# A change to a kernel

A Trainium2 kernel in raw Bass. Each change is traced through the code before it is run; then its result is given, and at the end why.

## The inputs

From the reference program:

~~~python
D_MODEL = 1024
BATCH = 1
SEQ = 512
DEPTH = 2
GLA_HEADS = 4
GLA_DK = 64
GLA_DV = 128
GLA_GATE_RANK = 16
GLA_GATE_TEMP = 16.0
GLA_CHUNK = 64
NSA_HEADS = 8
NSA_KV_GROUPS = 2
NSA_HPG = NSA_HEADS // NSA_KV_GROUPS
NSA_DH = 64
NSA_CMP_BLOCK = 32
NSA_CMP_STRIDE = 16
NSA_CMP_HIDDEN = 128
NSA_SEL_BLOCK = 64
NSA_TOPN = 16
NSA_WINDOW = 512
NSA_QBLOCK = 128
NSA_BRANCHES = 3
SGU_WIDTH = 2 * D_MODEL
SGU_GROUPS = 8
SGU_CHUNK = 128
FFN_HIDDEN = 4 * D_MODEL
NORM_EPS = 1e-6
NEG_BIG = -1e30
POS_BIG = 1e30
EVEN_PROJ_SIZES = (GLA_HEADS * GLA_DK, GLA_HEADS * GLA_DK, GLA_HEADS * GLA_DV, GLA_GATE_RANK, GLA_HEADS * GLA_DV, NSA_HEADS * NSA_DH, NSA_KV_GROUPS * NSA_DH, NSA_KV_GROUPS * NSA_DH, NSA_KV_GROUPS * NSA_DH, NSA_KV_GROUPS * NSA_DH, NSA_KV_GROUPS * NSA_DH, NSA_KV_GROUPS * NSA_DH, NSA_HEADS * NSA_BRANCHES)
EVEN_PROJ_WIDTH = sum(EVEN_PROJ_SIZES)
EVEN_MIX_WIDTH = GLA_HEADS * GLA_DV + NSA_HEADS * NSA_DH
DEPTH_2 = 1
GRID_W = 64
HEAD_DIM = 64
def setup_inputs(seed=0):
    out = dict(first_inputs(seed))
    for name, value in second_inputs(seed + 1).items():
        if name != "x":
            out[name + "_2"] = value
    return out
def setup_inputs(seed=0):
    import zlib
    import numpy as np
    out = dict(_drawn_inputs(seed))
    spreads = {}
    factors = {'nsa_gate_b': 4.689,
     'o_ln_g': 3.8,
     'o_ln_b': 22.564,
     'ln0_b_2': 2.8,
     'b_in_2': 8.0,
     'na_rpb_2': 42.814,
     'swa_sink_2': 64.0,
     'b_out_2': 3.355,
     'ln1_b_2': 2.782,
     'b_ff1_2': 6.871,
     'b_ff2_2': 3.332,
     'ln2_b_2': 2.795}
    for name, (base, spread) in spreads.items():
        noise = np.random.default_rng([zlib.crc32(name.encode()), seed]).standard_normal(out[name].shape)
        drawn = base * np.exp(spread * noise) if base else spread * noise
        out[name] = jnp.asarray(drawn.astype(out[name].dtype))
    for name, factor in factors.items():
        out[name] = (out[name] * factor).astype(out[name].dtype)
    return out
~~~

## The kernel

This version passes the check below. Parts that the changes do not touch are left out, as marked.

~~~python
from contextlib import ExitStack
import numpy as np
import concourse.bass as bass
from concourse import mybir
F32 = mybir.dt.float32
F32R = mybir.dt.float32r
BF16 = mybir.dt.bfloat16
ACT = mybir.ActivationFunctionType
ALU = mybir.AluOpType
AX = mybir.AxisListType
P = 128
T = 512
# ... lines 13 to 32 left out
STAGES = [("mix0_in", 23), ("mix0_gla", 4), ("mix0_nsa", 4), ("ffn0", 64), ("sgu_in", 32), ("sgu_out", 16), ("ffn1", 64),
          ("mix2_in", 18), ("mix2_gate", 16), ("mix2_branch", 8),
          ("mix2_out", 8), ("ffn2", 64)]
# ... lines 36 to 109 left out
LED = ("mix0_in", "ffn0", "ffn1", "mix2_in", "ffn2")
# ... lines 111 to 122 left out
TAIL_AT = {"ffn0": 4, "sgu_out": 6, "ffn1": 7, "mix2_out": 9, "ffn2": 11}
# ... lines 124 to 169 left out
def build(nc, stream, x, vec, con, rope, cmp_pos, cmp_w1, cmp_w2, gate_w, w_s, b_s, rpb, mask, out, stop=None):
    with ExitStack() as ctx:
# ... lines 172 to 299 left out
        def pe_free_bank(pe, bank, n, more=0):
# ... lines 301 to 307 left out
        def pe_panel(pe, n, operand, ready=None, more=0, free_more=0, blocks=range(KC), bank=None, free=True,
                     last=True, start=True, stop=True, split=True, looped=False):
            if free:
                pe_free(pe, n, free_more)
            if split:
# ... lines 313 to 315 left out
            for i, k in enumerate(blocks):
                if ready is not None:
                    pe.wait_ge(ready[0], ready[1] + k + 1)
# ... lines 319 to 359 left out
        STEPS = ([("rs", 0), ("step", 0), ("out", 0), ("step", 1), ("step", 2), ("out", 1), ("step", 3),
                  ("out", 2), ("out", 3), ("step", 4), ("step", 5), ("split", 2), ("step", 6), ("split", 3),
                  ("step", 7), ("last", 0), ("split", 4)],
                 [("rs", 1)] + [("step", k) for k in range(8)] + [("last", 1), ("split", 5), ("split", 6)])
        def tail_base(name):
            return BASE[name] + dict(STAGES)[name] - 4, TAIL_AT[name]
        def pe_tail(pe, name, operand, after, inside=lambda s, q, k: None):
# ... lines 367 to 387 left out
        def pe_quad(pe, name, ready, after):
            n0 = BASE[name]
            for s in range(2):
                for k in range(KC):
# ... lines 392 to 396 left out
                    hi_ready, lo_ready = ready(s, k)
# ... lines 398 to 427 left out
        def quad_out(eng, name, c):
            if c < 3:
                eng.wait_ge(sem("quad_done"), 3 * LED.index(name) + c + 1)
# ... lines 431 to 438 left out
        def dve_tail(dve, name, s, p, dst):
            n0, t0 = tail_base(name)
            if s == 0:
                dve.wait_ge(sem("tail_a"), t0 + p + 1)
            else:
                dve.wait_ge(panel_done, n0 + 2 * p + 2)
            src = ps[p if s else 4 + p][:, :].rearrange("p (c t) -> p c t", c=2)
            two = dst[:, 4 + 2 * p:6 + 2 * p, half(s)]
            ins = nc.vector.tensor_tensor(two, two, src, ALU.add)
            if s == 0:
                ins.then_inc(sem("tail_out"), 1)
            else:
                ins.then_inc(taken["dve"], 2)
# ... lines 452 to 517 left out
                        dve_post_add(dve, r, s, i)
                        if i >= 1:
                            lo(s, i - 1)
                    elif what == "last":
                        lo(s, KC - 1)
                    elif what == "out":
                        out(1, i)
                    else:
                        dve_split(dve, BASE[name] + i - AHEAD)
        def act_boundary(act, r, name, g_pre, square):
            def hi(s, k):
                act.wait_ge(sem("h_ready"), 16 * r + 8 * s + k + 1)
                nc.scalar.activation(xa[:, k, 0, half(s)], h[:, k, half(s)], ACT.Copy, scale=col("norm_g", g_pre * KC + k))\
                    .then_inc(sem("pre_hi"), 1)
            def split(q):
                act_split(act, BASE[name] + q - AHEAD)
            split(0)
            split(1)
            for q in range(4):
                square(0, q)
            act_post_sd(act, r, 0)
            hi(0, 0)
            square(1, 0)
            hi(0, 1)
            hi(0, 2)
            square(1, 1)
            hi(0, 3)
            square(1, 2)
            square(1, 3)
            split(2)
            hi(0, 4)
            hi(0, 5)
            act_post_sd(act, r, 1)
            split(3)
            hi(0, 6)
            hi(0, 7)
            split(4)
            for k in range(KC):
                hi(1, k)
            split(5)
            split(6)
        def pre_ready(name):
            return lambda s, k: tuple((sem(part), PRE_AT[name] + 8 * s + k + 1) for part in ("pre_hi", "pre_lo"))
        def dve_pre_lo(dve, g, k):
            dve.wait_ge(sem("pre_hi"), k + 1)
            nc.vector.scalar_tensor_tensor(out=xa[:, k, 1], in0=h[:, k], scalar=col("norm_g", g * KC + k),
                                           in1=xa[:, k, 0].bitcast(F32), op0=ALU.mult, op1=ALU.subtract)\
                .then_inc(sem("pre_lo"), 1)
        def act_pre(act, g, k):
            nc.scalar.activation(xa[:, k, 0], h[:, k], ACT.Copy, scale=col("norm_g", g * KC + k))\
                .then_inc(sem("pre_hi"), 1)
        def dve_squares(dve, i, beside):
            for k in range(1, KC):
                dve.wait_ge(sem("sq_ready"), 8 * i + k + 1)
                if k > 1:
                    dve.wait_ge(sem("sq_summed"), 8 * i + k)
                nc.vector.tensor_tensor(part[:, :], sq[:, 0] if k == 1 else part[:, :], sq[:, k % 2], ALU.add)\
                    .then_inc(sem("sq_summed"), 2 if k == 1 else 1)
                beside(k)
        def act_items(act, name, dst, src, n=KC, first=0):
            for k in range(n):
                act_item(act, ITEM[name] + k, dst[:, first + k], src(ITEM[name] + k))
        def pool_items(pool, name, dst, src, n=KC, first=0):
            for k in range(n):
                pool_item(pool, ITEM[name] + k, dst[:, first + k], src(ITEM[name] + k))
        def tile(i):
            return xf[:, i % 4]
        def pool_mean_full(pool, m, src, ready):
            for k in range(1, 4):
                pool.wait_ge(*ready(k))
                if k > 1:
                    pool.wait_ge(sem("mean_part"), MEAN_PART[m] + k - 1)
                nc.gpsimd.tensor_tensor(part[:, :], src[:, 0] if k == 1 else part[:, :], src[:, k], ALU.add)\
                    .then_inc(sem("mean_part"), 1)
# ... lines 592 to 597 stand in the diff
                mm = nc.tensor.matmul(ps[2 - 2 * s][:, half(s)], mean_w, src[:, k, half(s)], start=(m == 0 and k == 0),
                                      stop=k == KC - 1)
            mm.then_inc(sem("mean_summed"), 1)
        def dve_centre(dve, m, s, k, src):
            if k == 0:
                dve.wait_ge(sem("mean_summed"), 2 * m + s + 1)
            nc.vector.tensor_tensor(h[:, k, half(s)], src[:, k, half(s)], ps[2 - 2 * s][:, half(s)], ALU.subtract)\
                .then_inc(sem("centred"), 1)
        def pool_base_sum(pool):
            pool.wait_ge(sem("h_ready"), 48)
            for k in range(1, KC):
                if k > 1:
                    pool.wait_ge(sem("base_sum"), k - 1)
                nc.gpsimd.tensor_tensor(spare[:, :], h[:, 0] if k == 1 else spare[:, :], h[:, k], ALU.add)\
                    .then_inc(sem("base_sum"), 1)
        def pe_base_mean(pe):
            pe.wait_ge(sem("base_sum"), KC - 1)
            nc.tensor.matmul(ps[5][:, :], mean_w, spare[:, :], start=True, stop=True).then_inc(sem("base_mean"), 1)
        def dve_base_centre(dve, k):
            dve.wait_ge(sem("base_mean"), 1)
            dve.wait_ge(sem("sq_ready"), 8 * 2 + KC)
            nc.vector.tensor_tensor(h[:, k], h[:, k], ps[5][:, :], ALU.subtract).then_inc(sem("base_centred"), 1)
        def acc_final(s, k):
            n0, t0 = tail_base("ffn1")
            if k < 4:
                return taken["dve"], READS["dve"][n0 - 4 + k + 1]
            if s == 0:
                return sem("tail_out"), t0 + k // 2 - 1
            return taken["dve"], READS["dve"][n0 + 2 * (k // 2) - 2]
        def pe_gain_mean(pe, s, blocks):
            if blocks[0] == 4:
                pe.wait_ge(sem("gain"), 1)
                pe.wait_ge(*acc_final(s, 4))
                pe.wait_ge(sem("gain_part"), 7)
                nc.tensor.matmul(ps[2 - 2 * s][:, half(s)], mean_w, spare[:, half(s)], start=True, stop=False)
            for k in blocks:
                pe.wait_ge(*acc_final(s, k))
                mm = nc.tensor.matmul(ps[2 - 2 * s][:, half(s)], stat[:, GAIN, k:k + 1].to_broadcast([P, P]),
                                      acc[:, k, half(s)], start=False, stop=k == KC - 1)
                if k == KC - 1:
                    mm.then_inc(sem("mean_summed"), 1)
        def pool_gain_part(pool, k):
            pool.wait_ge(*acc_final(0, k))
            gain = col("norm_g", 7 * KC + k).to_broadcast([P, T])
            if k == 0:
                pool.wait_ge(sem("base_mean"), 1)
                nc.gpsimd.tensor_tensor(spare[:, :], acc[:, 0], gain, ALU.mult).then_inc(sem("gain_part"), 1)
                return
            pool.wait_ge(sem("gain_part"), 2 * k - 1)
            nc.gpsimd.tensor_tensor(gained[:, :], acc[:, k], gain, ALU.mult).then_inc(sem("gain_part"), 1)
            pool.wait_ge(sem("gain_part"), 2 * k)
            nc.gpsimd.tensor_tensor(spare[:, :], spare[:, :], gained[:, :], ALU.add).then_inc(sem("gain_part"), 1)
        def act_scale_sd(act, s):
            act.wait_ge(sem("post_summed"), 2 * 3 + s + 1)
            nc.scalar.activation(rs[:, half(s)], ps[6 + s][:, half(s)], ACT.Sqrt).then_inc(sem("post_sd"), 1)
            act.wait_ge(sem("post_sd"), 2 * 3 + s + 1)
            nc.scalar.activation(lneps[:, half(s)], rs[:, half(s)], ACT.Square, scale=ROOT8_LN).then_inc(sem("eps_sq"), 1)
        def dve_gain(dve, s, k):
            if k == 0:
                dve.wait_ge(sem("mean_summed"), s + 1)
            dve.wait_ge(sem("post_sq"), 8 * 3 + (k + 1 if k < 4 else 4 + 2 * s + k // 2 - 1))
            nc.vector.scalar_tensor_tensor(out=acc[:, k, half(s)], in0=acc[:, k, half(s)], scalar=col("norm_g", 7 * KC + k),
                                           in1=ps[2 - 2 * s][:, half(s)], op0=ALU.mult, op1=ALU.subtract)\
                .then_inc(sem("gained"), 1)
        def dve_base_scale(dve, s, k):
            if k == 0:
                dve.wait_ge(sem("post_sd"), 2 * 3 + s + 1)
                dve.wait_ge(sem("base_centred"), KC)
            nc.vector.tensor_tensor(h[:, k, half(s)], h[:, k, half(s)], rs[:, half(s)], ALU.mult)\
                .then_inc(sem("base_scaled"), 1)
        def dve_join(dve, s, k):
            dve.wait_ge(sem("base_scaled"), 8 * s + k + 1)
            dve.wait_ge(sem("gained"), 8 * s + k + 1)
            nc.vector.tensor_tensor(h[:, k, half(s)], h[:, k, half(s)], acc[:, k, half(s)], ALU.add)\
# ... lines 672 to 710 left out
        FFNS = ("ffn0", "ffn1", "ffn2")
        def pe_ffn(pe, s, ready, after, squares=None, tail=None, inside=lambda s, q, k: None):
            base = BASE[s]
            u0 = 4 * KC * FFNS.index(s)
            pe_quad(pe, s, ready, after)
# ... lines 716 to 737 left out
        def act_ffn(act, s, bias=None, r=None, squares=None):
            base = BASE[s]
            u0 = 4 * KC * FFNS.index(s)
# ... lines 741 to 753 left out
            for j in range(2 * KC):
# ... lines 755 to 757 left out
                if s == "ffn2" and j < KC:
# ... lines 759 to 782 left out
        def dve_ffn(dve, s):
            base = BASE[s]
            u0 = 4 * KC * FFNS.index(s)
# ... lines 786 to 792 left out
            def gather(g, j):
# ... lines 794 to 796 left out
                if g is first and s != "ffn2":
# ... lines 798 to 1119 left out
        def _(pool):
# ... lines 1121 to 1222 left out
            pool_ln(2, "ffn2", acc, False)
        @block.tensor
        def _(pe):
# ... lines 1226 to 1429 left out
            def beside_nsa(i):
# ... lines 1431 to 1456 left out
                if i in OUT_AT:
                    cmp_output(OUT_AT.index(i))
# ... lines 1459 to 1594 left out
                        pe.wait_ge(lo_done, n + 1)
                    for k in range(KC):
                        for w, xx in ((0, 0), (0, 1), (1, 0)):
                            mm = nc.tensor.matmul(ps[0 if s else 4][:, half(c)].rearrange("p (t d) -> p t d", t=2),
                                                  ring[:, SLOT[n], w, k * P:(k + 1) * P], y_block(KC * i + k, xx, 2 * s, 2),
                                                  start=(i == 0 and k == 0 and w == 0 and xx == 0),
                                                  stop=(i == 1 and k == KC - 1 and w == 1))
                    if s == 1:
                        mm.then_inc(panel_done, 1)
                        if q == 0:
                            pe_post(pe, 2, 0)
                    elif q == 3:
                        mm.then_inc(sem("tail_a"), 1)
            def tail3(s, q):
                if (s, q) == (0, 3):
                    pe_gain_mean(pe, 0, (4, 5))
                if (s, q) == (1, 0):
                    pe_post(pe, 3, 0)
            def inside3(s, q, k):
                if (s, q, k) == (1, 0, 3):
                    pe_gain_mean(pe, 0, (6, 7))
            pe_ffn(pe, "ffn1", pre_ready("ffn1"), sums(2)[1], 2, tail3, inside3)
            pe_var(pe, 0, 0, lnsq)
            pe_gain_mean(pe, 1, range(4, KC))
            pe_post(pe, 3, 1)
            def quad0(s, k):
                if s == 0 and k in (5, 6):
                    pe_var(pe, 0, 1, lnsq, range(4 * k - 20, 4 * k - 16))
            pe_quad(pe, "mix2_in", ln_ready(0), quad0)
            for i in range(5, 12):
                n = M2 + i
                pe_panel(pe, n, xa)
                if n - 1 in VT:
                    pe_value(pe, n - 1)
            pe_blocks(pe, M2 + 12, range(0, 2), xa)
            pe_value(pe, M2 + 11)
            G2 = BASE["mix2_gate"]
            def beside_na(i):
                if i == 1:
                    pe.wait_ge(sem("v_done"), 10)
                if i < NA_UNITS:
                    pe_blocks(pe, M2 + 12, [b for b in blocks_beside(i, 6, NA_UNITS) if b >= 2], xa)
                elif i < NA_UNITS + SWA_UNITS:
                    pe_blocks(pe, G2, blocks_beside(i - NA_UNITS, 12, SWA_UNITS), xa)
                for c in range(6):
                    if NA_END[c] + 1 != i:
                        continue
                    if c == 5:
                        pe.wait_ge(sem("rope_out"), 5)
                        pe_value(pe, M2 + 17)
                        continue
                    pe.wait_ge(taken["act"], READS["act"][M2 + 13 + c])
                    if c >= 1:
                        pe.wait_ge(sem("rope_out"), c)
                    nc.tensor.matmul(ps[3][:, :], cons[:, CON["rot"]:CON["rot"] + P], rtmp[:, c % 2],
                                     start=True, stop=True).then_inc(sem("rope_turn"), 1)
                if i == NA_UNITS - 1:
                    pe.wait_ge(sem("rope_out"), 5)
                if i == NA_UNITS + 1:
                    pe.wait_ge(sem("v_done"), 15)
            pe_attention(pe, U_NA, NU, (a_p, a_pt), beside_na)
            for j in range(12, 16):
                pe_panel(pe, G2 + j, xa)
            for c in range(KC):
                n = BASE["mix2_branch"] + c
                pe_panel(pe, n, xb, (sem("o_lo"), 0) if c == 0 else None, blocks=range(4), last=False)
                if c >= 2:
                    pe.wait_ge(sem("branch_taken"), c - 1)
                pe_panel(pe, n, xb, (sem("o_lo"), 0) if c == 0 else None, blocks=range(4, 8), free=False,
                         bank=ps[6 + c % 2])
            for k in range(4):
                pe_panel(pe, BASE["mix2_out"] + k, xs, item_ready("mixed") if k == 0 else None)
            def pe_ln(m, name, src):
                n0, t0 = tail_base(name)
# ... lines 1669 to 1675 stand in the diff
                        pe_mean(pe, m, 1, src, lambda i: (taken["dve"], READS["dve"][n0 + 2 * (i // 2) - 2]))
                    if s == 0 and k == 5:
                        pe_var(pe, m, 1, xfh)
                return tail, quad
            tail, quad = pe_ln(1, "mix2_out", h)
            pe_tail(pe, "mix2_out", xs, tail)
            pe_ffn(pe, "ffn2", ln_ready(1), quad, None, pe_ln(2, "ffn2", acc)[0])
            pe_mean(pe, 2, 1, acc, lambda k: (taken["dve"], READS["dve"][BASE["ffn2"] + 60 + 2 * (k // 2) - 2]))
            pe_var(pe, 2, 1, xfh)
        @block.scalar
        def _(act):
            chain = Chain(act, "act_chain")
            act.wait_ge(sem("warm"), 1)
            nc.scalar.activation(rs[:, 0:2], spare[:, 0:2], ACT.Copy)
            act.wait_ge(sem("first_in"), 16)
            nc.scalar.activation(ring[:, 0, 0, 0:T], raw[:, 0, 1, 0:T], ACT.Copy).then_inc(sem("first_hi"), 1)
            act.wait_ge(sem("vecs_in"), 16)
            for k in range(KC):
                if k in (2, 4, 6):
                    act_split(act, k // 2 - AHEAD)
                act.wait_ge(sem(f"x_in{k}"), 16)
                act_pre(act, 0, k)
                if k == 0:
                    act.wait_ge(landed[0], 16)
                    nc.scalar.activation(ring[:, 0, 0, T:2 * T], raw[:, 0, 1, T:2 * T], ACT.Copy).then_inc(hi_done, 1)
            for k in range(KC):
                act_square(act, 0, k, h[:, k])
            act_split(act, M0 + 1)
            nc.scalar.activation(rs[:, 0:2], spare[:, 0:2], ACT.Sqrt)
            act.wait_ge(sem("cons_in"), 16)
            act.wait_ge(sem("x_summed"), 1)
            nc.scalar.activation(stat[:, 15, 0:TB], ps[2][:, 0:TB], ACT.Sqrt, bias=con_col("eps6"))
            nc.scalar.activation(ps[7][:, :], ps[7][:, :], ACT.Sqrt, bias=con_col("eps6")).then_inc(sem("pre_sd"), 1)
            def copy_out(n, dst, func=ACT.Copy, **kw):
                act.wait_ge(panel_done, n + 1)
                return nc.scalar.activation(dst, ps[BANK[n]][:, :], func, **kw).then_inc(taken["act"], 1)
            def gla_gates(p):
                act.wait_ge(sem("gla_gate"), p + 1)
                chain(nc.scalar.activation(g_b[:, p], ps[4 + p][:, :], ACT.Identity, bias=col("gla_b", p)))
                chain(nc.scalar.activation(g_t[:, p], g_b[:, p], ACT.Abs))
            def gla_logs():
                for p in range(2):
                    chain(nc.scalar.activation(g_t[:, p], g_t[:, p], ACT.Exp, scale=-1.0))
                for p in range(2):
                    nc.scalar.activation(g_t[:, p], g_t[:, p], ACT.Ln, bias=con_col("one")).then_inc(sem("gla_ln"), 1)
            def gla_exps(p):
                act.wait_ge(sem("gla_cum"), p + 1)
                nc.scalar.activation(xf[:, 2 + p], g_b[:, p], ACT.Exp)
                nc.scalar.activation(xf[:, p], g_b[:, p], ACT.Exp, scale=-1.0)
                act.wait_ge(sem("gla_diff"), p + 1)
                nc.scalar.activation(g_t[:, p], g_t[:, p], ACT.Exp).then_inc(sem("gla_exp"), 1)
            def gla_keys_out(p):
                act.wait_ge(sem("gla_zero"), 1)
                act.wait_ge(sem("gla_kturn"), p + 1)
                for odd in range(2):
                    r = slice(HD * odd, HD * odd + HD)
                    nc.scalar.activation(g_ke[r, p, :, odd], ps[4 + p][r, :].rearrange("p (t d) -> p t d", t=TB),
                                         ACT.Copy).then_inc(sem("gla_ke"), 1)
            def gla_scores_out(hd):
                act.wait_ge(sem("gla_scores"), hd + 1)
                for odd in range(2):
                    r = slice(HD * odd, HD * odd + HD)
                    src = ps[4 + hd][r, :].rearrange("p (t d) -> p t d", t=TB)[:, :, HD * odd:HD * odd + HD]
                    nc.scalar.activation(g_at[r, hd, :, HD * odd:HD * odd + HD], src, ACT.Copy)\
                        .then_inc(sem("gla_scores_out"), 1)
            def gla_out(t):
                for odd in range(2):
                    bank = ps[(6 if t % 2 else 4) + odd]
                    act.wait_ge(sem("gla_out"), 2 * t + odd + 1)
                    dst = g_o[:, t].rearrange("p (q o d) -> p q o d", q=2, o=2)[:, :, odd]
                    nc.scalar.activation(dst, bank[:, 0:256].rearrange("p (q d) -> p q d", q=2), ACT.Copy)\
                        .then_inc(sem("gla_out_taken"), 1)
            for i in range(21):
                n = M0 + i
# ... lines 1750 to 1930 left out
            def split_to(name, q):
                act_split(act, BASE[name] + q - AHEAD)
            split_to("mix2_in", 0)
            split_to("mix2_in", 1)
# ... lines 1935 to 1940 left out
            split_to("mix2_in", 2)
            act_post_square(act, 3, "ffn1", 1, 1)
            split_to("mix2_in", 3)
            act_var_sd(act, 0, 0)
            for k in range(KC):
                act_ln_out(act, 0, 0, k, "ln0_b")
                if k == 1:
                    act_scale_sd(act, 1)
            for k in range(KC):
                act_var_square(act, 0, 1, k, lnsq)
            split_to("mix2_in", 4)
            act_var_sd(act, 0, 1)
            for k in range(KC):
                act_ln_out(act, 0, 1, k, "ln0_b")
            for q in (5, 6):
                split_to("mix2_in", q)
            for i in range(12):
                n = M2 + i
                if i >= 4:
                    act_split(act, n)
                b = col("b_in", i)
                if i < 4:
                    quad_out(act, "mix2_in", i)
                    nc.scalar.activation(by_piece(a_q[:, i]), by_row(ps[BANK[n]][:, :]), ACT.Identity,
                                         bias=bqa[:, i:i + 1], scale=HD ** -0.5).then_inc(taken["act"], 1)
                elif i < 8:
                    act.wait_ge(panel_done, n + 1)
                    for q in range(2):
                        dst = a_k[:, i - 4].rearrange("p (q e r c) -> p q r e c", q=2, e=4, r=NA_ROWS)[:, q]
                        keys = ps[BANK[n]][:, :].rearrange("p (r e q c) -> p q r e c", r=NA_ROWS, e=4, q=2)[:, q]
                        ins = nc.scalar.activation(dst, keys, ACT.Identity, bias=b)
                    ins.then_inc(taken["act"], 1)
                else:
                    act_value(act, n, b)
            def beside(i, first, count, take):
                units = NA_UNITS if count == 6 else SWA_UNITS
                if 0 <= i < units:
                    for b in blocks_beside(i, count, units):
                        if b % KC == 0 and take is None:
                            act_split(act, first + b // KC)
                        if b % KC == KC - 1 and take is not None:
                            take(b // KC)
            def split_na(i):
                beside(i, M2 + 12, 6, None)
                beside(i - NA_UNITS, BASE["mix2_gate"], 12, None)
            def take_swa(c):
                b = col("b_in", 12 + c)
                if c == 5:
                    act_value(act, M2 + 17, b)
                    return
                if c >= 2:
                    act.wait_ge(sem("rope_out"), c - 1)
                copy_out(M2 + 12 + c, rtmp[:, c % 2], ACT.Identity, bias=b)
            def take_gate(j):
                copy_out(BASE["mix2_gate"] + j, sig[:, j], ACT.Identity, bias=col("b_in", 18 + KC * (j % 2) + j // 2))
            def sigmoid(j):
                act.wait_ge(taken["act"], READS["act"][BASE["mix2_gate"] + j + 1])
                nc.scalar.activation(sig[:, j], sig[:, j], ACT.Sigmoid).then_inc(sem("sig_ready"), 1)
            def beside_na(i):
                beside(i, M2 + 12, 6, take_swa)
                beside(i - NA_UNITS, BASE["mix2_gate"], 12, take_gate)
            act_table(ACT.Exp)
            act_attention(act, U_NA, NU, (a_p, a_pt), split_na, beside_na, out_heads)
            act_table(ACT.Sigmoid)
            for j in range(12, 16):
                act_split(act, BASE["mix2_gate"] + j)
                take_gate(j)
                sigmoid(j - 12)
            for c in range(KC):
                act_split(act, BASE["mix2_branch"] + c)
                for j in range(2 * c + 4, min(2 * c + 6, 2 * KC)):
                    sigmoid(j)
                act_item(act, ITEM["mixed"] + c, xs[:, c], tile(ITEM["mixed"] + c))
            act_table(ACT.Sqrt)
            for k in range(5):
                act_split(act, BASE["mix2_out"] + k)
            split_to("ffn2", 0)
# ... lines 2018 to 2028 stand in the diff
            act_var_sd(act, 1, 1)
            for k in range(KC):
                act_ln_out(act, 1, 1, k, "ln1_b")
            for q in (5, 6):
                split_to("ffn2", q)
            act_ffn(act, "ffn2", "b_ff1")
            for s in range(2):
                for k in range(KC):
                    act_var_square(act, 2, s, k, xfh)
                act_var_sd(act, 2, s)
                for k in range(KC):
                    act.wait_ge(sem("normed"), 16 * 2 + 8 * s + k + 1)
                    nc.scalar.activation(h[:, k, half(s)], h[:, k, half(s)], ACT.Identity, bias=col("ln2_b", k))\
                        .then_inc(sem("y_ready"), 1)
        @block.vector
        def _(dve):
            chain = Chain(dve, "dve_chain")
            nc.vector.memset(spare[:, :], 1.0).then_inc(sem("warm"), 1)
            dve.wait_ge(sem("first_hi"), 1)
            nc.vector.tensor_tensor(ring[:, 0, 1, 0:T], raw[:, 0, 1, 0:T], ring[:, 0, 0, 0:T].bitcast(F32),
                                    ALU.subtract).then_inc(sem("first_lo"), 1)
            dve.wait_ge(sem("vecs_in"), 16)
            for k in range(KC):
                dve_pre_lo(dve, 0, k)
                if k == 0:
                    dve.wait_ge(hi_done, 1)
                    nc.vector.tensor_tensor(ring[:, 0, 1, T:2 * T], raw[:, 0, 1, T:2 * T], ring[:, 0, 0, T:2 * T].bitcast(F32),
                                            ALU.subtract).then_inc(lo_done, 1)
                if k in (1, 3, 5):
                    dve_split(dve, k // 2 + 1 - AHEAD)
            dve_squares(dve, 0, lambda k: None)
            dve_split(dve, M0 + 1)
            nc.vector.tensor_scalar(stat[:, 8, 4:12], vecs[:, VEC["sink"]:VEC["sink"] + 8], -1.0, None, ALU.mult)
            chain(nc.vector.tensor_scalar(bqa[:, :], vecs[:, VEC["b_in"]:VEC["b_in"] + 4], HD ** -0.5, None,
                                          ALU.mult))
            dve.wait_ge(sem("cons_in"), 16)
            dve.wait_ge(sem("pre_sd"), 1)
            nc.vector.reciprocal(stat[:, 15, TB:2 * TB], stat[:, 15, 0:TB])
            chain(nc.vector.reciprocal(rs[:, :], ps[7][:, :]))
            def gla_decay(p):
                dve.wait_ge(sem("gla_ln"), p + 1)
                chain(nc.vector.scalar_tensor_tensor(out=g_b[:, p], in0=g_b[:, p], scalar=0.0, in1=g_t[:, p],
                                                     op0=ALU.min, op1=ALU.subtract))
                chain(nc.vector.tensor_scalar(g_t[:, p], g_b[:, p], 1.0 / 16.0, None, ALU.mult))
                nc.vector.tensor_tensor_scan(g_b[:, p], cons[:, CON["scan"]:CON["scan"] + T], g_t[:, p], 0.0,
                                             ALU.mult, ALU.add).then_inc(sem("gla_cum"), 1)
                dve.wait_ge(sem("gla_cum"), p + 1)
                bc = g_b[:, p].rearrange("p (c i) -> p c i", i=GLA_CHUNK)
                nc.vector.tensor_tensor(g_t[:, p].rearrange("p (c i) -> p c i", i=GLA_CHUNK),
                                        bc[:, :, GLA_CHUNK - 1:GLA_CHUNK].to_broadcast([P, 2 * TB, GLA_CHUNK]), bc,
                                        ALU.subtract).then_inc(sem("gla_diff"), 1)
            def gla_scale(p):
                dve.wait_ge(sem("gla_exp"), p + 1)
                dve.wait_ge(taken["dve"], 5)
                nc.vector.tensor_tensor(g_t[:, p], g_t[:, p], g_k[:, p], ALU.mult).then_inc(sem("gla_kend"), 1)
                nc.vector.tensor_copy(stat[:, 2 + p, 0:8], xf[:, 2 + p, GLA_CHUNK - 1::GLA_CHUNK])
                dve.wait_ge(sem("gla_kend"), p + 1)
                nc.vector.tensor_tensor(g_q[:, p], g_q[:, p], xf[:, 2 + p], ALU.mult)
                nc.vector.tensor_tensor(g_k[:, p], g_k[:, p], xf[:, p], ALU.mult).then_inc(sem("gla_kt"), 1)
            def gla_step(c):
                dve.wait_ge(sem("gla_ds"), c + 1)
                if c == 0:
                    nc.vector.memset(g_s[:, 0], 0.0)
                    dve.wait_ge(sem("gla_kt"), 2)
                else:
                    dve.wait_ge(sem("gla_state"), c)
                for p in range(2):
                    for odd in range(2):
                        r = slice(HD * odd, HD * odd + HD)
                        src = ps[4 + c % 2][r, (2 * p + odd) * P:(2 * p + odd + 1) * P]
                        if c == 0:
                            ins = nc.vector.tensor_copy(g_s[r, 1, p], src)
                        else:
# ... lines 2102 to 2274 left out
            def beside_nsa(i):
# ... lines 2276 to 2289 left out
                if i in OUT_AT:
                    cmp_add(OUT_AT.index(i))
# ... lines 2292 to 2335 left out
            def out_tail(name):
                return lambda s, q: dve_tail(dve, name, s, q // 2, acc) if q % 2 else None
# ... lines 2338 to 2432 left out
            def split_to(name, q):
                dve_split(dve, BASE[name] + q - AHEAD)
# ... lines 2435 to 2440 left out
            split_to("mix2_in", 0)
            split_to("mix2_in", 1)
            for p in range(2):
                dve_tail(dve, "ffn1", 0, p, acc)
# ... lines 2445 to 2447 left out
            dve_tail(dve, "ffn1", 1, 0, acc)
            dve_tail(dve, "ffn1", 1, 1, acc)
            split_to("mix2_in", 2)
            split_to("mix2_in", 3)
# ... lines 2452 to 2458 left out
            split_to("mix2_in", 4)
# ... lines 2460 to 2462 left out
            for q in (5, 6):
                split_to("mix2_in", q)
            def rope_out(c):
                dve.wait_ge(sem("rope_turn"), c + 1)
                s = HD ** -0.5 if c < 4 else 1.0
                nc.vector.scalar_tensor_tensor(out=rtmp2[0][:, :], in0=rtmp[:, c % 2], scalar=s, in1=ropes[:, 0],
                                               op0=ALU.mult, op1=ALU.mult)
                chain(nc.vector.scalar_tensor_tensor(out=rtmp2[1][:, :], in0=ps[3][:, :], scalar=s,
                                                     in1=ropes[:, 1], op0=ALU.mult, op1=ALU.mult))
                dst = w_q[:, c] if c < 4 else w_k[:, 0]
                nc.vector.tensor_tensor(dst, rtmp2[0][:, :], rtmp2[1][:, :], ALU.add).then_inc(sem("rope_out"), 1)
                dve.wait_ge(sem("rope_out"), c + 1)
            for i in range(4, 12):
                n = M2 + i
                dve_split(dve, n)
                if n - 1 in VT:
                    dve_value(dve, n - 1, a_v[:, :, (i - 9) * P:(i - 8) * P])
            dve_value(dve, M2 + 11, a_v[:, :, 3 * P:4 * P])
            def beside(i, first, count):
                units = NA_UNITS if count == 6 else SWA_UNITS
                if 0 <= i < units:
                    for b in blocks_beside(i, count, units):
                        if b % KC == 0:
                            dve_split(dve, first + b // KC)
            def beside_na(i):
                beside(i, M2 + 12, 6)
                beside(i - NA_UNITS, BASE["mix2_gate"], 12)
                for c in range(6):
                    if NA_END[c] + 1 != i:
                        continue
                    if c == 0:
                        dve.wait_ge(sem("pool_in2"), 32)
                    if c < 5:
                        rope_out(c)
                    else:
                        dve_value(dve, M2 + 17, w_v[:, :, :])
            def mix_values(i):
                if i in (0, 1):
                    dve.wait_ge(sem("v_done"), 10)
                    nc.vector.tensor_copy(a_vm[0:64, i], a_v[0:64, 2 + i]).then_inc(sem("v_done"), 1)
                    nc.vector.tensor_copy(a_vm[64:P, i], a_v[64:P, i]).then_inc(sem("v_done"), 1)
            dve_attention(dve, chain, U_NA, NU, (a_p, a_pt), mix_values, beside_na, out_heads)
            for j in range(12, 16):
                dve_split(dve, BASE["mix2_gate"] + j)
            for k in range(KC):
                nc.vector.tensor_scalar(h[:, k], h[:, k], ALPHA, col("b_out", k), ALU.mult, ALU.add)\
                    .then_inc(sem("h_scaled"), 1)
            for c in range(KC):
                n = BASE["mix2_branch"] + c
                i = ITEM["mixed"] + c
                dve_split(dve, n)
                dve.wait_ge(panel_done, n + 1)
                dve.wait_ge(sem("sig_ready"), 2 * c + 2)
                xf_free(dve, i)
                nc.vector.tensor_tensor(sig[:, 2 * c], sig[:, 2 * c], ps[BANK[n]][:, :], ALU.mult)\
                    .then_inc(taken["dve"], 1)
                chain(nc.vector.tensor_tensor(sig[:, 2 * c + 1], sig[:, 2 * c + 1], ps[6 + c % 2][:, :], ALU.mult))
                nc.vector.tensor_tensor(xf[:, i % 4], sig[:, 2 * c], sig[:, 2 * c + 1], ALU.add)\
                    .then_inc(sem("xf_ready"), 1)
                dve.sem_inc(sem("branch_taken"), 1)
            dve.wait_ge(sem("h_scaled"), KC)
            B = BASE["mix2_out"]
            for k in range(4):
                dve_split(dve, B + k)
                dve.wait_ge(panel_done, B + k + 1)
                nc.vector.tensor_tensor(h[:, k], h[:, k], ps[BANK[B + k]][:, :], ALU.add).then_inc(taken["dve"], 1)
            dve_split(dve, B + 4)
            def dve_ln(m, name, src, g, following=None):
                def split(q):
                    if following is not None:
                        split_to(following, q)
                split(0)
                split(1)
                for p in range(2):
# ... lines 2537 to 2553 stand in the diff
                    dve_norm(dve, m, 1, k, g)
                if following is not None:
                    for q in (5, 6):
                        split(q)
            dve_ln(1, "mix2_out", h, "ln1_g", "ffn2")
            dve_ffn(dve, "ffn2")
            dve_ln(2, "ffn2", acc, "ln2_g")
def packed(inputs):
    f = {k: np.asarray(v) for k, v in inputs.items()}
    def panels(w, cols=None):
        w = w if cols is None else w[:, cols]
        n = w.shape[1] // P
        return w.reshape(KC, P, n, P).transpose(2, 1, 0, 3).reshape(n, P, KC * P)
    def halves(w):
        return w.reshape(4, P, 4, 2, P).transpose(2, 1, 3, 0, 4).reshape(4, P, KC * P)
    def paired(first):
        hd = np.arange(8 * HD).reshape(2, 4, HD).transpose(1, 0, 2).reshape(-1)
        return first + hd
    def quad(w):
        return w.reshape(4, 2, P, T).transpose(0, 2, 1, 3).reshape(4, P, KC * P)
    def led(w, cols=None):
        w = w if cols is None else w[:, cols]
        return np.concatenate([quad(w[:, :T]), panels(w[:, T:])])
    def first(w):
        v = 5 * P
        return np.concatenate([quad(w[:, :T]), panels(w[:, T:v]), quad(w[:, v:v + T]), panels(w[:, v + T:])])
    def ffn(w1, w2):
        parts = []
        for g in range(FF // D):
            parts += [(panels if g else led)(w1[:, g * D:(g + 1) * D]), panels(w2[g * D:(g + 1) * D])]
        return parts
    r = np.arange
    w = f["e_w_in"][0]
    misc = np.concatenate([1024 + r(32), 2832 + r(24), 2728 + r(72)])
    even = np.concatenate([misc, r(0, 1024), r(1040, 1552), paired(1552), r(2320, 2832), r(2064, 2320)])
    w2 = f["w_in_2"][0]
    two = np.concatenate([r(0, 1536), paired(1536), r(2048, 2304)])
    gates = np.concatenate([np.concatenate([2304 + c * P + r(P), 3328 + c * P + r(P)]) for c in range(KC)])
    gp = panels(w2, gates)
    branch = panels(np.concatenate([f["w_branch_na_2"][0], f["w_branch_swa_2"][0][paired(0)]], 0))
    ow = f["o_w_out"][0]
    stream = np.concatenate(
        [first(w[:, even]), halves(f["e_w_out"][0][:512]), halves(f["e_w_out"][0][512:][paired(0)]), *ffn(f["ffn_w1"][0], f["ffn_w2"][0]), *[quad(f["o_w_in"][0][:, c:c + T]) for c in range(2 * D, 4 * D, T)],
         panels(f["o_w_in"][0][:, :2 * D]), np.stack([panels(ow[:D]), panels(ow[D:])], 1).reshape(16, P, KC * P), *ffn(f["ffn_w1"][1], f["ffn_w2"][1]), led(w2, two), gp, branch,
         panels(f["w_out_2"][0]), *ffn(f["w_ff1_2"][0], f["w_ff2_2"][0])])
    def cols(v):
        return v.reshape(-1, P).T
    gate_b = np.zeros((P, 1), np.float32)
    gate_b[32:56, 0] = f["nsa_gate_b"][0]
    b_in = f["b_in_2"][0]
    parts = [f["norm_g"], f["gla_b_gate"], f["gla_norm"], None, f["ln0_g_2"], f["ln0_b_2"], f["ln1_g_2"],
             f["ln1_b_2"], f["ln2_g_2"], f["ln2_b_2"], np.concatenate([b_in[two], b_in[2304:]]), f["b_out_2"],
             f["b_ff1_2"], f["b_ff2_2"], f["o_ln_g"], f["o_ln_b"]]
    vec = np.concatenate([gate_b if p is None else cols(p) for p in parts]
                         + [np.repeat(f["swa_sink_2"], P, 0)], 1)
    q, k = np.mgrid[0:P, 0:P]
    rot = np.zeros((P, P), np.float32)
    for hd in range(0, P, HD):
        for i in range(ROPE_HALF):
            rot[hd + ROPE_HALF + i, hd + i] = -1.0
            rot[hd + i, hd + ROPE_HALF + i] = 1.0
    scan = (r(T) % GLA_CHUNK != 0).astype(np.float32)[None].repeat(P, 0)
    tok = r(T).reshape(TB, P).T[:, :, None]
    seen = (CMP_STRIDE * r(32) + CMP_BLOCK - 1)[None, None] <= tok
    seen[:, :, N_CMP:] = False
    at_row, at_col = r(P) % 64 // PIECE, r(P) // 64 * PIECE + r(P) % PIECE
    key_col = (np.array([0, PIECE, 2 * PIECE, -PIECE])[:, None] + r(PIECE)[None])[None]
    near = np.empty((P, 3, 4, PIECE), bool)
    for t, table in NA_TABLES:
        start = (np.clip(16 * t + at_col - NA_KW // 2, 0, NA_W - NA_KW) - 16 * t)[:, None, None]
        near[:, table] = (key_col >= start) & (key_col < start + NA_KW)
    one = np.ones((P, 1), np.float32)
    con = np.concatenate([np.eye(P), np.full((P, P), 1.0 / D), rot, scan,
# ... lines 2627 to 2668 left out
~~~

## The check

Each version is built for the chip and then run in the instruction-level simulator with its race detector on. The run must end, and the outputs must be finite and agree with the reference within bounds. A version can fail by a data race, a semaphore race, a deadlock, NaN or inf, wrong values, a read of memory that it has not written, or a refusal by the build. The simulator fills memory that was never written with NaN and refuses most reads of bytes that still belong to an earlier tile. The race detector takes semaphore waits and drains, with what follows from them, as order. Queue order serves between TensorE's matmuls and transposes, except in the row-tile case below; on another engine it does not order a compute instruction's write after an earlier compute instruction's read, whatever the distance. It also counts as data races, when nothing orders them, two engines on one PSUM bank and 32-partition quadrant, reads included; two matmuls from different row tiles of one tiling mode into one bank and quadrant; and two Pool instructions in which different Q7 cores both read or both write the same 16 partitions, the cores being counted from each operand's start partition. A wait on an engine's compute instruction covers its earlier compute instructions. Most reads of SBUF or PSUM bytes last written under another tensor's name are refused, padding included.

## Change 1, to the kernel above

~~~diff
--- before.py
+++ after.py
@@ -592,6 +592,8 @@
         def pe_mean(pe, m, s, src, ready):
             if m > 0:
                 pe.wait_ge(sem("mean_part"), MEAN_PART[m] + 3)
+                if s == 1:
+                    pe.wait_ge(*ready(4))
                 nc.tensor.matmul(ps[2 - 2 * s][:, half(s)], mean_w, part[:, half(s)], start=True, stop=False)
             for k in range(0 if m == 0 else 4, KC):
                 pe.wait_ge(*ready(k))
@@ -1669,7 +1671,7 @@
                 def tail(s, q):
                     if s == 1 and q == 0:
                         pe_mean(pe, m, 0, src, lambda k: (sem("tail_out"), t0 + k // 2 - 1))
-                    if (s, q) == (1, m):
+                    if s == 1 and q == 1:
                         pe_var(pe, m, 0, xfh)
                 def quad(s, k):
                     if s == 0 and k == 1:
@@ -2018,11 +2020,11 @@
             split_to("ffn2", 1)
             for k in range(KC):
                 act_var_square(act, 1, 0, k, xfh)
+            split_to("ffn2", 2)
             act_var_sd(act, 1, 0)
             for k in range(KC):
                 act_ln_out(act, 1, 0, k, "ln1_b")
-                if k in (4, 7):
-                    split_to("ffn2", 2 + (4, 7).index(k))
+            split_to("ffn2", 3)
             for k in range(KC):
                 act_var_square(act, 1, 1, k, xfh)
             split_to("ffn2", 4)
@@ -2537,17 +2539,15 @@
                     dve_tail(dve, name, 0, p, src)
                 for k in range(KC):
                     dve_centre(dve, m, 0, k, src)
-                    if k == 5:
-                        dve_tail(dve, name, 1, 0, src)
+                dve_tail(dve, name, 1, 0, src)
+                split(2)
                 dve_var_rs(dve, chain, m, 0)
                 for k in range(KC):
                     dve_norm(dve, m, 0, k, g)
-                    if k == (3 if m == 1 else 1):
-                        dve_tail(dve, name, 1, 1, src)
-                split(2)
+                dve_tail(dve, name, 1, 1, src)
+                split(3)
                 for k in range(KC):
                     dve_centre(dve, m, 1, k, src)
-                split(3)
                 split(4)
                 dve_var_rs(dve, chain, m, 1)
                 for k in range(KC):
~~~

### Trace

1. The hunks in order.
 - `pe_mean`: for m > 0 and s == 1, adds `pe.wait_ge(*ready(4))` before the matmul from `part` into `ps[0][:, half(1)]`. It touches `taken["dve"]`.
 - `pe_ln` `tail`: `pe_var(pe, m, 0, xfh)` moves from (1, m) to (1, 1).
 - ACT before ffn2: `split_to("ffn2", 2)` moves from after `act_ln_out` k=4 to before `act_var_sd(act, 1, 0)`. Split 3 stands after the loop, as it did after k=7.
 - `dve_ln`: `dve_tail(.., 1, 0)` moves from after centre k=5 to after centre k=7. Split 2 moves before `dve_var_rs(.., 0)`. `dve_tail(.., 1, 1)` moves from after norm k=3 (m=1) or k=1 (m=2) to after norm k=7. Split 3 moves before the s=1 centres. Banks are `ps[0]` and `ps[1]`; the data is `src[:, 4:8, half(1)]`.

2. Value of the added wait. For m=1 and m=2 the s=1 lambda is `(taken["dve"], READS["dve"][n0 + 2 * (i // 2) - 2])`, with n0 written as `BASE["ffn2"] + 60` for m=2. At 4 it is READS[n0+2]; at 6 it is READS[n0+4]. `acc_final` uses READS[n+1] as the count once panel n is taken, so READS[n0+2] is the count after panels n0 and n0+1. `dve_tail` s=1 p=0 gives `ins.then_inc(taken["dve"], 2)`, so the wait means exactly that `ps[0]` has been read. The k=4 trip of the loop already waited for this same value. It can be met, and later waits on the semaphore do not fall below it.

3. Does the write into `ps[0]` remain ordered after `dve_tail(.., 1, 0)`? Formerly the tail came before centre k=6, so PE's wait in `pe_var` on the eight squares implied it. Now the tail follows centre k=7, and the squares no longer imply it. The first s=1 matmul writes `ps[0][:, half(1)]`, the bank that the tail reads, and the Trainium skill's PSUM page says two engines in one bank and quadrant collide whatever the address. The added wait stands ahead of that matmul and closes this for both values of m. For s=0 the bank is `ps[2]`, which the moved tails do not touch.

4. Can the added wait deadlock? For m=1, PE reaches `pe_mean(.., 1, ..)` in the quad callback at s=0, k=1. DVE reaches `dve_tail(.., 1, 0)` after eight s=0 centres, which need `mean_summed` from `pe_mean` s=0 at (1, 0). The tail needs `panel_done` n0+2, given by the s=1 matmuls of q=0 and q=1. All of this precedes the quad on PE. For m=2, `pe_mean(pe, 2, 1, ...)` comes after the whole tail. No edge points back.

5. `pe_var` at (1, 1). For m=1 the place is unchanged, since m equals 1. For m=2 it moves one panel earlier. It needs the eight `act_var_square(act, 2, 0, k, xfh)`, which need the s=0 centres; these need only `pe_mean` s=0 and the s=0 tails. None needs PE's q=2 or q=3 of s=1. `dve_tail(.., 1, 0)` needs q=0 and q=1, issued before `pe_var`. `dve_tail(.., 1, 1)` needs n0+4 and runs after the norms; PE gets to q=2 and q=3 once the squares exist. No cycle.

6. Is the bank of `pe_var` free there? The body of `pe_var` is left out, so its bank is not printed. If it were `ps[0]`, the delayed tail would matter. `ps[0]` is the bank of the s=1 mean, and the stage at mix2_in also runs `pe_var(pe, 0, 0, lnsq)` before the s=1 gain mean in `ps[0]`. Nothing printed places the variance in `ps[0]`. Other earlier readers are covered: the squares' waits order earlier ACT work, and centres order the earlier DVE reads.

7. Splits on ACT and DVE. `split(q)` stands for panel BASE+q, as `BASE[name] + q - AHEAD` shows; the relative order 0 to 6 is kept on both engines, so `hi_done` and `lo_done` counts keep their meaning. Split 2 on DVE follows the centres and tail (1, 0). ACT offers split 2 after its eight squares, which need those same centres, already issued. The ring slot condition in `act_split` is left out. The tail panels are n0 to n0+3, released in s=1 order; PE completes q=0 and q=1 before `pe_var`, so release of n0 or n0+1 needs nothing behind split 2. Then ACT goes on to `act_var_sd(1, 0)`, and DVE to `dve_var_rs`. No mutual wait.

8. Split 3. DVE: norms 0 to 7, tail (1, 1), split 3, then centres of s=1. ACT: eight `act_ln_out`, then split 3. The ln_outs need norms already issued; tail (1, 1) needs `panel_done` n0+4, reached by PE after `pe_var` s=0. So even a slot of n0+3 would be free. The s=1 squares on ACT come after split 3, and DVE's s=1 centres after its own split 3: consistent. Split 4 follows the squares on ACT and the centres on DVE, as before.

9. PE quad for ffn2 while tail (1, 1) is later: could it be starved or race on `ps[1]`? Quad k=0 needs the hi and lo parts of k=0, made from norm 0, which does not wait for the quad. Its bank waits are left out. Formerly tail (1, 1) came after norm k=3, so `normed` of k=0 did not order `ps[1]` either; a use of that bank at quad k=0 had to be ordered by something else, and `taken["dve"]` is still incremented. If the quad does wait for tail (1, 1), that tail waits only for norms and for n0+4. At k=1 `pe_mean` waits for both tails, reached by DVE without the quad's later trips; split 3, needed for later blocks, precedes the s=1 centres on DVE and does not depend on them.

10. Data on DVE. For m=1 `src` is `h`: s=0 centres and norms work on half 0 of it, while the s=1 tails add into `two = dst[:, 4 + 2 * p:6 + 2 * p, half(s)]`, half 1. For m=2 `src` is `acc`. The s=1 centres read the tail's result; centre k=0 waits on `mean_summed` 2m+2, and PE waited for READS[n0+4], after tail (1, 1). So that read-after-write is ordered by semaphores, including for m=2 where the splits do nothing.

11. s=0 data. `pool_mean_full` sums full rows k 0 to 3 into `part`, and the s=0 mean waits `MEAN_PART[m] + 3`. The moved lines do not write those rows. `part` for s=1 is the same value. `dve_var_rs` keeps its place before the norms, with its `chain`; removing interleaved tails removes no needed wait, since the order between statistics and norms never rested on a tail.

12. Weighing. Every moved line is a reordering whose waits can still be met. The riskiest access is the s=1 mean matmul into `ps[0]` against the later `dve_tail(.., 1, 0)`, closed by `pe.wait_ge(*ready(4))`. What is left is the unseen variance bank and slot waits, where no printed line shows a fault. The forecast is a pass.

Verdict before the run: it passes the check (chance of passing: 88 in 100).

### Result

The version passed the check.

## Why change 1 passed

A near version failed with a data race:

~~~text
PsumBankConflict: PSUM bank conflict (core 0): PE WRITE(ps0) and the earlier DVE READ(ps0) both use PSUM bank 0, partitions 0-31, and nothing orders them: the earlier instruction is DVE instruction #1695 and engine PE is only synchronized with DVE instructions through #1694.
Prior Instruction I-18013 : DVE TensorTensor out=[dt.float32@acc_68_set+2304:[[4096, 128], [512, 2], [1, 256]]] in=[dt.float32@acc_68_set+2304:[[4096, 128], [512, 2], [1, 256]], dt.float32@ps0_set:[[512, 128], [1, 512]]] op=AluOpType.add  update:S[dve_taken]+=2
[cut]
~~~

From that version to this one:

~~~diff
--- before.py
+++ after.py
@@ -593,4 +593,6 @@
             if m > 0:
                 pe.wait_ge(sem("mean_part"), MEAN_PART[m] + 3)
+                if s == 1:
+                    pe.wait_ge(*ready(4))
                 nc.tensor.matmul(ps[2 - 2 * s][:, half(s)], mean_w, part[:, half(s)], start=True, stop=False)
             for k in range(0 if m == 0 else 4, KC):
~~~

The change moves `dve_tail(dve, name, 1, 0, src)` from after centre k=5 to after centre k=7. That tail reads `ps[0]` and adds it into `src`. PE's next write to that bank is the first matmul of `pe_mean` at s=1, into `ps[2 - 2 * s][:, half(s)]`. With the tail ahead of the last two centres, a wait on the squares made from those centres would likely have covered it; placed after them, it is not covered. The matmul's own wait, `sem("mean_part")`, concerns Pool's sum, and the loop's `pe.wait_ge(*ready(k))`, whose first trip is k=4, comes only after the first write.

The added `if s == 1: pe.wait_ge(*ready(4))` puts that wait before the matmul. For s=1 it waits for `taken["dve"]` at READS[n0+2], the count that the tail's `ins.then_inc(taken["dve"], 2)` supplies.

The near version lacks only these two lines. Its message names a PE write of ps0 against a DVE add that reads ps0, updates `dve_taken` by 2 and is #1695, while PE is synchronized only through #1694. The operand `acc_68_set` with 256 columns fits the m=2 call, `dve_ln(2, "ffn2", acc, "ln2_g")`. The deciding rule, one bank and quadrant with nothing ordering the engines, comes from the message; the Trainium skill's PSUM page agrees.

On a chip. No chip run of this version is shown, and a pass in the simulator leaves that open.

The trace in hindsight. Steps 2 and 3 decided it: the lost cover for `ps[0]`, and the count that restores it before the first matmul. The near version's message confirms that pair. Step 6 rested on a guess about the bank in the left-out body of `pe_var`, and steps 7 to 9 on unseen ring-slot and quad bank waits; the pass settles these for the simulator only. Step 3's account of the former protection through `pe_var` also rests on unprinted waits, though the message's synchronization through #1694 fits it.

To carry over. When a PSUM read is moved later on one engine, check whether the next matmul into that bank was ordered only through an instruction the read used to precede, and whether an explicit wait now stands before the first write, not merely later in the loop.
